# A change to a kernel

A Trainium2 kernel in Tile. Each change is traced through the code before it is run; then its result is given, and at the end why.

## The inputs

From the reference program:

~~~python
D_MODEL = 1024
BATCH = 1
SEQ = 4096
DEPTH = 1
CHUNK = 64
D_MIX = D_MODEL
SB_WIDTH = D_MIX // 2
SB_HEADS = 8
SB_HEAD_DIM = SB_WIDTH // SB_HEADS
SB_QBLOCK = 128
ML_WIDTH = D_MIX - SB_WIDTH
ML_HEADS = 4
ML_HEAD_DIM = ML_WIDTH // ML_HEADS
CONV_K = 4
N_IN = 4 * SB_WIDTH + 5 * ML_WIDTH + 2 * ML_HEADS
EPS = 1e-6
GATE_SCALE = 0.1
kernel_name = "hymba_stickbreaking_mlstm_block"
_drawn_inputs = setup_inputs
def setup_inputs(seed: int = 0) -> dict:
    key = jax.random.key(seed)
    ks = jax.random.split(key, 12)
    x = jax.random.normal(ks[0], (BATCH, SEQ, D_MODEL), jnp.float32)
    norm_g = 1.0 + 0.01 * jax.random.normal(ks[1], (DEPTH, D_MODEL), jnp.float32)
    col_scale = jnp.concatenate([jnp.ones((N_IN - 2 * ML_HEADS,), jnp.float32),
                                 jnp.full((2 * ML_HEADS,), GATE_SCALE, jnp.float32)])
    w_in = jax.random.normal(ks[2], (DEPTH, D_MODEL, N_IN), jnp.float32) * (D_MODEL ** -0.5) * col_scale
    b_igate = 0.1 * jax.random.normal(ks[3], (DEPTH, ML_HEADS), jnp.float32)
    b_fgate = (jnp.linspace(3.0, 6.0, ML_HEADS, dtype=jnp.float32)[None, :]
               + 0.01 * jax.random.normal(ks[4], (DEPTH, ML_HEADS), jnp.float32))
    conv_w = jax.random.normal(ks[5], (DEPTH, CONV_K, 2 * ML_WIDTH), jnp.float32) * (CONV_K ** -0.5)
    conv_b = 0.01 * jax.random.normal(ks[6], (DEPTH, 2 * ML_WIDTH), jnp.float32)
    head_norm_g = 1.0 + 0.01 * jax.random.normal(ks[7], (DEPTH, ML_WIDTH), jnp.float32)
    w_out = jax.random.normal(ks[8], (DEPTH, D_MIX, D_MODEL), jnp.float32) * (D_MIX ** -0.5)
    final_norm_g = 1.0 + 0.01 * jax.random.normal(ks[9], (D_MODEL,), jnp.float32)
    return {"x": x, "norm_g": norm_g, "w_in": w_in, "b_igate": b_igate, "b_fgate": b_fgate,
            "conv_w": conv_w, "conv_b": conv_b, "head_norm_g": head_norm_g,
            "w_out": w_out, "final_norm_g": final_norm_g}
def setup_inputs(seed=0):
    import zlib
    import numpy as np
    out = dict(_drawn_inputs(seed))
    spreads = {}
    factors = {'norm_g': 6.009,
     'b_igate': 200.0,
     'conv_b': 27.427,
     'head_norm_g': 200.0,
     'final_norm_g': 185.208}
    for name, (base, spread) in spreads.items():
        noise = np.random.default_rng([zlib.crc32(name.encode()), seed]).standard_normal(out[name].shape)
        drawn = base * np.exp(spread * noise) if base else spread * noise
        out[name] = __import__('jax').numpy.asarray(drawn.astype(out[name].dtype))
    for name, factor in factors.items():
        out[name] = (out[name] * factor).astype(out[name].dtype)
    return out
~~~

## The kernel

This version passes the check below. Parts that the changes do not touch are left out, as marked.

~~~python
from collections import defaultdict
from contextlib import ExitStack
import concourse.bass as bass
import concourse.tile as tile
from concourse import mybir
from concourse._compat import with_exitstack
from concourse.masks import make_identity
F32 = mybir.dt.float32
F32R = mybir.dt.float32r
F16 = mybir.dt.float16
I32 = mybir.dt.int32
AF = mybir.ActivationFunctionType
# ... lines 13 to 19 left out
NB = SEQ // 512
# ... lines 21 to 29 left out
T_SLOTS = 12
# ... lines 31 to 60 left out
def dense_pass(ctx, tc, x2, norm_g, win_k, wout_k, fn_g, out2, scr_u, scr_m, dram):
    nc = tc.nc
    V, G, A, PE, SP = nc.vector, nc.gpsimd, nc.scalar, nc.tensor, nc.sync
# ... lines 64 to 80 left out
    V.tensor_scalar(out=gk, in0=gp, scalar1=1.0 / SU, scalar2=None, op0=ALU.mult)
# ... lines 82 to 87 left out
    with tc.For_i(0, SB_H, 1) as h:
        for j, c0 in enumerate((C_SBQ, C_SBK, C_SBZ, C_SBV)):
            SP.dma_start(out=w4[:, j], in_=win_k[:, :, bass.ds(h * SB_D + c0, SB_D)])
# ... lines 91 to 110 left out
    G.iota(kpos, pattern=[[1, 512]], base=0, channel_multiplier=0, allow_small_or_imprecise_dtypes=True)
    qp0 = pl.tile([128, 1], F32, name="d_qp0")
    G.iota(qp0, pattern=[[0, 1]], base=0, channel_multiplier=1, allow_small_or_imprecise_dtypes=True)
# ... lines 114 to 127 left out
    with tc.For_i(0, SB_H // 2, 1) as pair:
        for odd in range(2):
# ... lines 130 to 132 left out
            with tc.For_i(0, NT, 1) as qb:
# ... lines 134 to 137 left out
                for kb in range(NB - 1, -1, -1):
                    PE.matmul(zps, qT, kT[:, kb * 512:(kb + 1) * 512], start=True, stop=True)
                    A.activation(out=bb, in_=zps, func=AF.Sigmoid, scale=-(SB_D ** -0.5))
                    A.activation(out=ss, in_=zps, func=AF.Sigmoid, scale=SB_D ** -0.5)
# ... lines 142 to 179 left out
        G.tensor_scalar(out=s1, in0=s1, scalar1=1.0 / DM, scalar2=EPS, op0=ALU.mult, op1=ALU.add)
        G.tensor_tensor(out=s1, in0=s1, in1=mh, op=ALU.pow)
        V.scalar_tensor_tensor(out=xt, in0=xt, scalar=s1, in1=fg, op0=ALU.mult, op1=ALU.mult)
        SP.dma_start(out=out2[bass.ds(i * 128, 128), :], in_=xt)
@with_exitstack
def main_pass(ctx, tc, x2, norm_g, win, win_k, b_ig, b_fg, conv_w, conv_b, hn_g, wout_k, fn_g,
              out2, scr_u, scr_m, scr_w, scr_M, scr_E, flag):
    nc = tc.nc
    V, G, A, PE, SP = nc.vector, nc.gpsimd, nc.scalar, nc.tensor, nc.sync
    const = ctx.enter_context(tc.tile_pool(name="const", bufs=1))
    wp = ctx.enter_context(tc.tile_pool(name="wp", bufs=1))
# ... lines 191 to 195 left out
    def ps_tile(tag, shape):
        nb = {"pj": 2, "zu": 3, "at": 1, "o": 2}[tag]
        return pp.tile(shape, F32, tag=tag, name="ps_" + tag, bufs=nb)
    PH = {"kl0": (2560, 1), "kl1": (2560, 1), "v": (2112, 5), "z": (2048, 4), "yx": (2048, 1),
          "bP": (2048, 2), "sA": (2048, 4), "ATh": (2048, 2), "ATl": (2048, 2), "O": (2048, 1),
# ... lines 201 to 204 left out
    def at(g, phase=None, fn=None):
        if phase is None:
            g, phase = g
        acts[g, phase].append(fn)
# ... lines 209 to 229 left out
    def split(h, l, src, eng_l=None):
        A.activation(out=h, in_=src, func=AF.Copy)
        (eng_l or V).tensor_tensor(out=l, in0=src, in1=h.bitcast(F32), op=ALU.subtract)
# ... lines 233 to 235 left out
    class Prep:
        def __init__(self, sid, pieces=None):
            self.sid, self.pieces = sid, pieces
        def top(self):
            m = sm.tile([128, 24], F32, tag="wm", name="wm")
            n = 0
            for r, _, _, _ in self.pieces:
                V.tensor_reduce(out=m[:, n:n + r.shape[1]], in_=r, op=ALU.max, axis=AX.X, apply_absolute_value=True)
                n += r.shape[1]
            mk = m[:, 0:n].rearrange("p (a k) -> p a k", k=KT)
            V.tensor_tensor(out=mk, in0=mk, in1=CT[:, 64:72].unsqueeze(1).to_broadcast([128, n // KT, KT]), op=ALU.mult)
            mx = sm.tile([128, 1], F32, tag="wx", name="wx")
            V.tensor_reduce(out=mx, in_=m[:, 0:n], op=ALU.max, axis=AX.X, apply_absolute_value=True)
            self.mb = sm.tile([128, 128], F32, tag="wmb", name="wmb")
            V.tensor_copy(out=self.mb, in_=mx[:, 0:1].to_broadcast([128, 128]))
        def scale(self):
            ps = ps_tile("zu", [128, 128])
            PE.transpose(ps, self.mb, idf)
            mx = sm.tile([128, 1], F32, tag="wx", name="wx")
            V.tensor_reduce(out=mx, in_=ps, op=ALU.max, axis=AX.X)
            V.tensor_scalar(out=mx, in0=mx, scalar1=1e-30, scalar2=1.0 / W_TOP, op0=ALU.max, op1=ALU.mult)
            V.reciprocal(out=SC[:, self.sid, 0:1], in_=mx)
            V.tensor_scalar(out=SC[:, self.sid, 1:2], in0=mx, scalar1=1.0 / SU, scalar2=None, op0=ALU.mult)
            self.gs = sm.tile([128, KT], F32, tag="wgs", name="wgs")
            V.tensor_scalar(out=self.gs, in0=CT[:, 64:72], scalar1=SC[:, self.sid, 0:1], scalar2=None, op0=ALU.mult)
        def split(self, engines):
            for (r, k0, h, l), e in zip(self.pieces, engines):
                self.mult(r, k0, e)
                A.activation(out=h, in_=r, func=AF.Copy)
                e.tensor_tensor(out=l, in0=r, in1=h, op=ALU.subtract)
        def mult(self, r, k0, e):
            kk, c = r.shape[1], r.shape[2]
            e.tensor_tensor(out=r, in0=r, in1=self.gs[:, k0:k0 + kk].unsqueeze(2).to_broadcast([128, kk, c]), op=ALU.mult)
        def mults(self):
            for r, k0, _, _ in self.pieces:
                self.mult(r, k0, G)
        def highs(self, dsts):
            self.pieces = [(r, k0) + tuple(d()) for (r, k0, _, _), d in zip(self.pieces, dsts)]
# ... lines 274 to 288 left out
    def w_raw(box, rawap):
# ... lines 290 to 292 left out
        box.append(r)
    def w_move(sid, c0, when, dsts):
        prep = Prep(sid)
        raws = [[] for _ in dsts]
        steps = (lambda: prep.top(), lambda: prep.scale(), lambda: prep.mults(), lambda: prep.highs(dsts), lambda: prep.lows())
        for i in range(len(dsts)):
            at(when[0], fn=lambda i=i: w_raw(raws[i], win_k[:, :, c0 + 128 * i:c0 + 128 * i + 128]))
        def begin():
            prep.pieces = [(r[0], 0, None, None) for r in raws]
        at((when[0][0], "post"), fn=begin)
        for w, fn in zip(when[1:], steps):
            at(w, fn=fn)
    def w_first(sid, dst, c0, tag, eng_l=G):
        pieces = []
        for j in range(2):
            r = ph_tile(tag, [128, 4, 128])
            SP.dma_start(out=r, in_=win_k[:, 4 * j:4 * j + 4, c0:c0 + 128])
            pieces.append((r, 4 * j, dst[:, 0, 4 * j:4 * j + 4, :], dst[:, 1, 4 * j:4 * j + 4, :]))
# ... lines 311 to 325 left out
        (eng_l or V).tensor_tensor(out=u[:, 1], in0=src, in1=u[:, 0], op=ALU.subtract)
        u_store(p)
    def x_in(p):
        t = us[p] = stage()
        SP.dma_start(out=t, in_=x2[p * 128:(p + 1) * 128, :])
    rnorm = {}
    def u_stats(p):
        t = us[p]
        ss = rnorm[p] = sm.tile([128, 1], F32, tag="ss", name="ss")
        ss2 = sm.tile([128, 2], F32, tag="ss2", name="ss2")
        for half in range(2):
            A.activation(out=ph_tile("yx", [128, 512]), in_=t[:, half * 512:(half + 1) * 512], func=AF.Square, scale=DM ** -0.5 / SU,
                         accum_out=ss2[:, half:half + 1])
        G.tensor_scalar(out=ss, in0=ss2[:, 0:1], scalar1=ss2[:, 1:2], scalar2=EPS / SU ** 2, op0=ALU.add, op1=ALU.add)
        G.tensor_tensor(out=ss, in0=ss, in1=mhalf[:, 0:1], op=ALU.pow)
    def u_scale(p):
        t = us[p]
        V.tensor_scalar(out=t, in0=t, scalar1=rnorm.pop(p), scalar2=None, op0=ALU.mult)
    ggrid = []
    def grid_consts():
        one = ph_tile("yx", [128, 32])
        gs = const.tile([128, 4, 32], F32R, name="gs")
        V.tensor_reduce(out=one, in_=idf.rearrange("p (a j) -> p j a", a=4), op=ALU.add, axis=AX.X)
        for a in range(4):
            V.tensor_copy(out=gs[:, a, :], in_=one)
        ggrid.append(gs)
# ... lines 352 to 358 left out
    def grid_stats(p):
        t = us[p].rearrange("p (k b i) -> p k b i", k=KT, b=4)
        ss4 = sm.tile([128, 4], F32, tag="ss4", name="ss4")
        for b in range(4):
            A.activation(out=ph_tile("yx", [128, KT, 32]), in_=t[:, :, b, :], func=AF.Square, scale=DM ** -0.5 / SU,
                         accum_out=ss4[:, b:b + 1])
        sq = gq4[p] = sm.tile([128, 2, 4], F32R, tag="sq", name="sq")
        G.tensor_copy(out=sq[:, 0, :], in_=ss4)
        G.tensor_tensor(out=sq[:, 1, :], in0=ss4, in1=sq[:, 0, :].bitcast(F32), op=ALU.subtract)
    def grid_sum(p):
        ps = ps_tile("zu", [128, 2, 4])
# ... lines 370 to 372 left out
        V.tensor_reduce(out=r4, in_=ps.rearrange("p e b -> p b e"), op=ALU.add, axis=AX.X)
        G.tensor_scalar(out=r4, in0=r4, scalar1=EPS / SU ** 2, scalar2=None, op0=ALU.add)
        G.tensor_tensor(out=r4, in0=r4, in1=mhalf, op=ALU.pow)
# ... lines 376 to 388 left out
    def u_T(p, half):
        t, u = us[p], u_of(p)
        ks = slice(4 * half, 4 * half + 4)
        ps = ps_tile("zu", [128, 4, 128])
# ... lines 393 to 396 left out
        V.tensor_tensor(out=u[:, 1, ks, :], in0=ps, in1=u[:, 0, ks, :], op=ALU.subtract)
# ... lines 398 to 401 left out
    def t_quantum(g, wt, B, finish):
        run(g, "pre")
        ps = ps_tile("pj", [128, 512])
# ... lines 405 to 412 left out
        run(g, "post")
    def n_mm(ps, p, w, c0, n, first, last, passes=None):
# ... lines 415 to 417 left out
        for j, (i, k) in enumerate(order):
            a, b = ops[i]
            PE.matmul(ps[:, c0:c0 + n], u[:, a, k, :], w[:, b, k, 0:n],
                      start=first and j == 0, stop=last and j == len(order) - 1)
    def sb_nat(sw, Q, i):
        ps = ps_tile("pj", [128, 512])
        n_mm(ps, 4 * Q + i, WN[sw], 0, 264 if sw == 0 else 256, True, True)
        fin_v(sw, 4 * Q + i, ps)
# ... lines 426 to 441 left out
    def sb_scales(s):
        for pair in range(2):
            q, k = (inv(WTS[s, f"{n}{pair}"]) for n in "qk")
            for j, f in enumerate((1.0, -1.0)):
                V.tensor_scalar(out=SX[:, s, pair, j:j + 1], in0=q, scalar1=f * SB_D ** -0.5 / S_QKV ** 2, scalar2=k,
                                op0=ALU.mult, op1=ALU.mult)
    def sb_zscales(s):
        for pair in range(2):
            V.tensor_scalar(out=SX[:, s, pair, 2:3], in0=inv(WTS[s, f"z{pair}"]), scalar1=1.0 / (S_QKV * S_A),
                            scalar2=inv(WNS[s]), op0=ALU.mult, op1=ALU.mult)
    def sb_carry(pair):
        G.tensor_copy(out=kh[:, 2 * pair:2 * pair + 2, 0:128], in_=kh[:, 2 * pair:2 * pair + 2, 512:640])
        G.tensor_copy(out=kl[pair][:, :, 0:128], in_=kl[pair][:, :, 512:640])
    def fin_z(sid, key, tag):
        def f(ps):
            t = ph_tile(tag, [128, 512])
            A.activation(out=t, in_=ps, func=AF.Sigmoid, scale=inv(sid))
            if key[0] == "sb":
                c = ph_tile("zc", [128, 512])
                A.activation(out=c, in_=ps, func=AF.Copy, scale=SX[:, key[1] // NB, key[2], 2:3])
# ... lines 462 to 466 left out
    def fin_q(pair):
        def f(ps):
            a, b = 2 * pair, 2 * pair + 1
            lo, hi = slice(0, 64), slice(64, 128)
            A.activation(out=qs[lo, a, :], in_=ps[lo], func=AF.Copy, scale=S_QKV)
            A.activation(out=qs[hi, b, :], in_=ps[hi], func=AF.Copy, scale=S_QKV)
            for d, e, h in ((hi, lo, a), (lo, hi, b)):
# ... lines 474 to 476 left out
    def fin_k(pair):
        def f(ps):
            a, b = 2 * pair, 2 * pair + 1
            lo, hi = slice(0, 64), slice(64, 128)
            for d, e, h in ((lo, hi, a), (hi, lo, b)):
                A.activation(out=kh[d, h, 128:640], in_=ps[d], func=AF.Copy, scale=S_QKV)
                SP.dma_start(out=kh[e, h, 128:640], in_=kh[d, h, 128:640])
            for e, odd, h in ((lo, 0, a), (hi, 1, b)):
# ... lines 485 to 487 left out
    def fin_v(s, p, ps, scale=S_QKV, gate_scale=None):
        t = ph_tile("v", [128, 4, 128], F16)
        src = ps[:, 0:256].rearrange("p (h d) -> p h d", h=4)
        A.activation(out=t[:, :, 0:64], in_=src, func=AF.Copy, scale=scale)
        V.scalar_tensor_tensor(out=t[:, :, 64:128], in0=src, scalar=scale, in1=t[:, :, 0:64],
                               op0=ALU.mult, op1=ALU.subtract)
        vt[p] = t
        if s == 0:
            V.tensor_scalar(out=GR[:, p % NT, :], in0=ps[:, 256:264], scalar1=gate_scale or inv(WNS[s]), scalar2=None, op0=ALU.mult)
    def s1(s, B, u):
        head, half = divmod(u, 2)
        pair, odd = divmod(head, 2)
        z = ps_tile("zu", [128, 2, 256])
# ... lines 501 to 504 left out
        b = ph_tile("bP", [128, 2, 256])
        sg = ph_tile("sA", [128, 2, 256])
        A.activation(out=b, in_=z, func=AF.Sigmoid, scale=SX[:, s, pair, 1:2])
        A.activation(out=sg, in_=z, func=AF.Sigmoid, scale=SX[:, s, pair, 0:1])
# ... lines 509 to 516 left out
        V.tensor_tensor_scan(out=bf, data0=bf, data1=D1[:, ::-1], initial=1.0, op0=ALU.mult, op1=ALU.max)
        G.tensor_tensor(out=sg[:, :, 0:255], in0=sg[:, :, 0:255], in1=b[:, :, 1:256], op=ALU.mult)
# ... lines 519 to 522 left out
    def s2(B, u):
# ... lines 524 to 526 left out
        ps = ps_tile("at", [128, 4, 128])
# ... lines 528 to 533 left out
        h = ph_tile("ATh", [128, 4, 128], F16)
        l = ph_tile("ATl", [128, 4, 128], F16)
        A.activation(out=h[:, i:, :], in_=ps[:, i:, :], func=AF.Copy, scale=S_A)
        V.scalar_tensor_tensor(out=l[:, i:, :], in0=ps[:, i:, :], scalar=S_A, in1=h[:, i:, :], op0=ALU.mult, op1=ALU.subtract)
        ust[B, u] = (h, l)
    otile = {}
    def av(s, head, blocks, first=False):
        o = otile[head]
        for (p, q, t, n) in blocks:
            if p < s * NT:
                continue
            q0 = q * 128
            PE.matmul(o[:, q0:q0 + 128 * n], vt[p][:, head, :], t, start=first, stop=False, skip_group_check=True)
# ... lines 547 to 557 left out
    def s3b(s, B, u):
        head, half = divmod(u, 2)
        if half == 0:
            hl = ust.pop((B, u))
            otile[head] = ps_tile("o", [128, 512])
# ... lines 563 to 572 left out
    def s_flush(B):
        sg = lastd.pop("d")
        ps = ps_tile("at", [128, 4, 128])
        PE.transpose(ps[:, 0, :], sg[:, 1, 128:256], idf)
        h = ph_tile("ATh", [128, 4, 128], F16)
        l = ph_tile("ATl", [128, 4, 128], F16)
        A.activation(out=h[:, 0, :], in_=ps[:, 0, :], func=AF.Copy, scale=S_A)
        V.scalar_tensor_tensor(out=l[:, 0, :], in0=ps[:, 0, :], scalar=S_A, in1=h[:, 0, :], op0=ALU.mult, op1=ALU.subtract)
# ... lines 581 to 584 left out
    def sb_out(s, B, head):
# ... lines 586 to 592 left out
        V.tensor_tensor(out=t[d], in0=o[d], in1=t[d], op=ALU.add)
        if odd:
            z = zs.pop(("sb", B, pair))
# ... lines 596 to 601 left out
    def gate_T(b, which):
        ps = ps_tile("zu", [4, 512])
# ... lines 604 to 613 left out
    def gate_e(b):
        A.activation(out=gt["fa"], in_=gt["fa"], func=AF.Exp, scale=-1.0)
# ... lines 616 to 620 left out
        V.tensor_tensor(out=fm, in0=fm, in1=fa, op=ALU.subtract)
# ... lines 622 to 627 left out
        V.tensor_tensor(out=a, in0=ir, in1=bb, op=ALU.subtract)
# ... lines 629 to 640 left out
        V.tensor_tensor(out=v3(R[0:4]), in0=mp[:, 4 * b:4 * b + 4].unsqueeze(2).to_broadcast([4, 4, 128]), in1=v3(M), op=ALU.subtract)
        V.tensor_tensor(out=v3(R[32:36]), in0=v3(a), in1=v3(M)[:, :, 127:128].to_broadcast([4, 4, 128]), op=ALU.subtract)
        V.scalar_tensor_tensor(out=R[64:68], in0=bb, scalar=-1.0, in1=M, op0=ALU.mult, op1=ALU.subtract)
# ... lines 644 to 647 left out
    def gate_cols(b):
        ps = ps_tile("zu", [128, 4, 128])
# ... lines 650 to 652 left out
        V.tensor_copy(out=COLS[:, 4 * b:4 * b + 4, :, :], in_=src[:, :, 1:4, 0:4])
    ys, mD, mE, mK, mC, mH, mvt = {}, {}, {}, {}, {}, {}, {}
    def fin_conv(sid, s, b, hh, isk):
        grp = (4 if isk else 0) + 2 * s + hh
        hl = halo[:, 2 * hh + isk, :]
        def f(ps):
# ... lines 659 to 663 left out
            A.activation(out=raw[:, 3:515], in_=ps, func=AF.Copy, scale=inv(sid))
            A.activation(out=y, in_=raw[:, 3:515], func=AF.Identity, scale=CT[:, 24 + grp:25 + grp], bias=CT[:, 32 + grp:33 + grp])
# ... lines 666 to 671 left out
    def fin_vo(sw, p, ps):
# ... lines 673 to 675 left out
        A.activation(out=t[:, 0:260].rearrange("p (h e) -> p h e", h=2)[:, :, 0:128],
                     in_=ps[:, 0:256].rearrange("p (h e) -> p h e", h=2), func=AF.Copy, scale=inv(WNS[sw]))
        A.activation(out=t[:, 260:516], in_=ps[:, 256:512], func=AF.Sigmoid, scale=inv(WBS[sw]))
# ... lines 679 to 681 left out
    def ml_load(s, b):
        for hh in range(2):
            h = 2 * s + hh
            mD[hh] = ph_tile("bP", [128, 4, 128])
            mE[hh] = ph_tile("sA", [128, 4, 128])
# ... lines 687 to 693 left out
        V.tensor_tensor(out=D, in0=D, in1=col(b, 2, h).to_broadcast([128, 4, 128]), op=ALU.subtract)
        G.affine_select(out=D, in_=D, pattern=[[0, 4], [1, 128]], base=0, channel_multiplier=-1,
                        compare_op=ALU.is_ge, fill=1e30)
    def ml_exp(hh):
        A.activation(out=mD[hh], in_=mD[hh], func=AF.Exp, scale=-1.0)
    def m1(s, b, hh):
        h = 2 * s + hh
        yq, yk = ys[hh, 0], ys[hh, 1]
        sc = ps_tile("zu", [128, 4, 128])
        kt = ps_tile("at", [128, 4, 128])
# ... lines 704 to 707 left out
        V.tensor_tensor(out=mD[hh], in0=sc, in1=mD[hh], op=ALU.mult)
        kw = ph_tile("ATh", [128, 4, 128])
        V.tensor_tensor(out=kw, in0=kt, in1=col(b, 0, h).to_broadcast([128, 4, 128]), op=ALU.mult)
# ... lines 711 to 713 left out
        V.tensor_copy(out=dec[hh], in_=mE[hh][:, :, 127])
        V.tensor_tensor(out=e, in0=e, in1=ys[hh, 0], op=ALU.mult)
    dec = [const.tile([128, 4], F32, name=f"dec{i}") for i in range(2)]
    def m2(s, b, hh, p0):
# ... lines 718 to 723 left out
        for half, tag in ((0, "o"), (1, "zu")):
            ps = ps_tile(tag, [128, 2, 130])
            for j in range(2):
                c = 2 * half + j
                PE.matmul(ps[:, j, :], mK[hh][:, c, :], vaug(p0 + c, hh), start=True, stop=True)
            for j in range(2):
                c = 2 * half + j
                V.scalar_tensor_tensor(out=C[:, c + 1, :], in0=C[:, c, :], scalar=dec[hh][:, c:c + 1], in1=ps[:, j, :],
                                       op0=ALU.mult, op1=ALU.add)
    def m3(s, b, hh, p0):
        h = 2 * s + hh
        H = ph_tile("ATl", [128, 4, 128])
        dn = sm.tile([128, 4], F32, tag="dn", name="dn")
        bs = sm.tile([128, 4, 6], F32, tag="bs", name="bs")
        mv = sm.tile([128, 4, 2], F32, tag="mv", name="mv")
        qe = mE[hh]
        tiles = []
        for half in range(2):
            ps = ps_tile("zu", [128, 2, 130])
            for j in range(2):
                c = 2 * half + j
                PE.matmul(ps[:, j, :], mD[hh][:, c, :], vaug(p0 + c, hh), start=True, stop=False)
                PE.matmul(ps[:, j, :], qe[:, c, :], mC[hh][:, c, :], start=False, stop=True)
            tiles.append(ps)
            A.activation(out=dn[:, 2 * half:2 * half + 2], in_=ps[:, :, 128], func=AF.Abs)
        V.tensor_tensor(out=dn, in0=dn, in1=COLS[:, 4 * b:4 * b + 4, 1, h], op=ALU.max)
        V.reciprocal(out=dn, in_=dn)
        for c in range(4):
            V.scalar_tensor_tensor(out=H[:, c, :], in0=tiles[c // 2][:, c % 2, 0:128], scalar=dn[:, c:c + 1],
                                   in1=mvt[p0 + c][:, 260 + hh * 128:388 + hh * 128], op0=ALU.mult, op1=ALU.mult)
        for c in range(4):
            V.bn_stats(out=bs[:, c, :], in_=H[:, c, :])
            V.bn_aggr(out=mv[:, c, :], in_=bs[:, c, :])
        rs = sm.tile([128, 4], F32, tag="rs", name="rs")
        G.tensor_scalar(out=rs, in0=mv[:, :, 1], scalar1=EPS, scalar2=None, op0=ALU.add)
        G.tensor_tensor(out=rs, in0=rs, in1=mhalf, op=ALU.pow)
        mH[hh] = (H, mv, rs)
    def m3b(hh):
        H, mv, rs = mH[hh]
        for c in range(4):
            V.tensor_scalar(out=H[:, c, :], in0=H[:, c, :], scalar1=mv[:, c, 0:1], scalar2=rs[:, c:c + 1],
                            op0=ALU.subtract, op1=ALU.mult)
    def m4(s, b, hh):
        h = 2 * s + hh
        H = mH[hh][0]
        ps = ps_tile("at", [128, 4, 128])
        for c in range(4):
            PE.transpose(ps[:, c, :], H[:, c, :], idf)
        z = zs.pop(("ml", hh))
        V.scalar_tensor_tensor(out=z, in0=ps.rearrange("p c l -> p (c l)"), scalar=CT[:, 96 + h:97 + h], in1=z,
                               op0=ALU.mult, op1=ALU.mult)
        mix_store(z, b, 4 + h)
    WT, WN, WB = {}, {}, {}
    WTS, WNS, WBS = {}, {}, {}
    def sb_cols(s):
        return {"z0": C_SBZ + 256 * s, "z1": C_SBZ + 256 * s + 128, "q0": C_SBQ + 256 * s, "q1": C_SBQ + 256 * s + 128,
                "k0": C_SBK + 256 * s, "k1": C_SBK + 256 * s + 128}
    def ml_cols(s):
        return {"z0": C_MZ + 256 * s, "z1": C_MZ + 256 * s + 128, "q0": C_MQ + 256 * s, "q1": C_MQ + 256 * s + 128,
                "k0": C_MK + 256 * s, "k1": C_MK + 256 * s + 128}
    ORD = ["z0", "z1", "q0", "k0", "q1", "k1"]
    ORD2 = ["q0", "k0", "q1", "k1", "z0", "z1"]
    def sb_g(B):
        return SB_SLOTS * B
    def ml_g(B):
        return SB_TOTAL + ML_SLOTS * B
    c_g = SB_TOTAL + ML_TOTAL
    def blk_g(Q):
        return sb_g(Q) if Q < 2 * NB else ml_g(Q - 2 * NB)
    for B in range(2 * NB):
        s = B // NB
        for u in range(8):
            g = sb_g(B) + 5 + u
            at(g, "pre", lambda s=s, B=B, u=u: s1(s, B, u))
            at(g, "mid", lambda B=B, u=u: s1b(B, u))
            at(g + 2, "pre", lambda B=B, u=u: s2(B, u))
            at(g + 3, "pre", lambda s=s, B=B, u=u: s3(s, B, u))
            at(g + 3, "mid", lambda s=s, B=B, u=u: s3b(s, B, u))
        nxt = (B + 1) % NB != 0
        for pair in range(2):
            g = sb_g(B) + 8 + 4 * pair
            if nxt:
                at(g, "mid", lambda pair=pair: sb_carry(pair))
# ... lines 807 to 813 stand in the diff
    at(g + 3, "pre", lambda: s_flush2(2 * NB - 1))
    for p in range(4, 128 + 4):
        Q, i = divmod(p, 4)
        gq = blk_g(Q - 1)
        if p < NT:
            if Q == 1:
                at(gq + i, "pre", lambda p=p: x_in(p))
                at(gq + 1 + i, "pre", lambda p=p: (u_stats(p), u_scale(p)))
                gu = gq + i + 3
                at(gu, "pre", lambda p=p: u_T(p, 0))
                at(gu, "mid", lambda p=p: u_T(p, 1))
                at(gu, "post", lambda p=p: u_store(p))
            else:
                gu = gq + 2 * i
                at(gu - 7, "pre", lambda p=p: x_grid(p))
                at(gu - 5, "mid", lambda p=p: grid_stats(p))
                at(gu - 3, "pre", lambda p=p: grid_sum(p))
                at(gu - 2, "mid", lambda p=p: grid_scale(p))
                at(gu - 1, "pre", lambda p=p: grid_T(p))
                at(gu + 1, "pre", lambda p=p: u_split(p, V if p % 2 else G))
        elif p < 128:
            at(gq + 1 + i, "pre", lambda p=p: u_load(p))
    for b in range(NB):
        g = sb_g(NB + b)
        at(g, "pre", lambda b=b: gate_T(b, 0))
        at(g + 1, "pre", lambda b=b: gate_T(b, 1))
        at(g + 2, "mid", lambda b=b: gate_e(b))
        at(g + 4, "pre", lambda b=b: gate_ln(b))
        at(g + 4, "mid", lambda: G.memset(R, 0.0))
        at(g + 5, "pre", lambda b=b: gate_rows(b))
        at(g + 6, "pre", lambda b=b: gate_max(b))
        at(g + 7, "mid", lambda b=b: gate_args(b))
        at(g + 10, "mid", lambda b=b: gate_exp(b))
        at(g + 11, "pre", lambda b=b: gate_cols(b))
    for B in range(2 * NB):
        s, b = divmod(B, NB)
        g = ml_g(B)
        p0 = 4 * (2 * NB + B)
        at(g + 5, "post", lambda s=s, b=b: ml_load(s, b))
        for hh in range(2):
            at(g + 6 + hh, "post", lambda s=s, b=b, hh=hh: ml_prep(s, b, hh))
            at(g + 7 + hh, "mid", lambda hh=hh: ml_exp(hh))
            at(g + 7 + hh, "mid", lambda hh=hh: m_qe(hh))
            at(g + 8 + hh, "post", lambda s=s, b=b, hh=hh: m1(s, b, hh))
            at(g + 10 + hh, "pre", lambda s=s, b=b, hh=hh, p0=p0: m2(s, b, hh, p0))
            at(g + 11 + hh, "mid", lambda s=s, b=b, hh=hh, p0=p0: m3(s, b, hh, p0))
            at(g + 12 + hh, "mid", lambda hh=hh: m3b(hh))
            at(g + 14 + hh, "pre", lambda s=s, b=b, hh=hh: m4(s, b, hh))
    def dst_T(key):
        def f():
            WT[key] = wt_tile()
            return WT[key][:, 0], WT[key][:, 1]
        return f
    def dst_N(store, sw, tag, i):
        def f():
            if sw not in store:
                store[sw] = wn_tile(tag)
            return [store[sw][:, j, :, 128 * i:128 * i + 128] for j in range(2)]
        return f
    for name in ORD:
        WTS[0, name] = new_sid()
    WNS[0] = new_sid()
    def steps(g, *offs):
        return [(g + o, ph) for o, ph in offs]
    for sw in range(1, 4):
        cols = sb_cols(sw) if sw < 2 else ml_cols(sw - 2)
        sb = sw < 3
        for i, name in enumerate(ORD):
            gi = blk_g(NB * sw - 7 + i)
            WTS[sw, name] = new_sid()
            if sb:
                when = steps(gi, (0, "pre"), (1, "pre"), (2, "mid"), (3, "post"), (7, "mid"), (7, "post"))
            else:
                when = steps(gi, (4, "pre"), (5, "mid"), (6, "mid"), (6, "post"), (8, "pre"), (8, "post"))
            w_move(WTS[sw, name], cols[name], when, [dst_T((sw, name))])
        gi = blk_g(NB * sw - 1)
# ... lines 890 to 903 stand in the diff
    def total_top(src, n, top, out_scale, out_back, back):
        ps = ps_tile("zu", [128, 8])
        PE.matmul(ps[:, 0:n], ones, src, start=True, stop=True)
        mx = sm.tile([128, 1], F32, tag="wx", name="wx")
        V.tensor_reduce(out=mx, in_=ps[:, 0:n], op=ALU.max, axis=AX.X)
        V.tensor_scalar(out=mx, in0=mx, scalar1=1e-30, scalar2=1.0 / top, op0=ALU.max, op1=ALU.mult)
        V.reciprocal(out=out_scale, in_=mx)
        V.tensor_scalar(out=out_back, in0=mx, scalar1=back, scalar2=None, op0=ALU.mult)
    def wo_top(i):
        box = []
        def ld():
            r = stage()
            SP.dma_start(out=r, in_=wout_k[:, i, :])
            box.append(r)
        at(g3 + 2 * i, "pre", ld)
        at(g3 + 2 * i + 1, "mid", lambda: V.tensor_reduce(out=wom[:, i:i + 1], in_=box.pop(), op=ALU.max, axis=AX.X,
                                                         apply_absolute_value=True))
    for i in range(KT):
        wo_top(i)
    at(g3 + 17, "pre", lambda: total_top(wom, 8, M_TOP, SO[:, 0:1], SO[:, 1:2], 1.0))
    TW = []
    def tw_alloc():
        for _ in range(3):
            TW.append([wp.tile([128, 4, 512], F16, tag="wT", name="wT", bufs=T_SLOTS) for _ in range(2)])
        t = wp.tile([128, 2, 4, 512], F16, tag="wna", name="wna", bufs=2)
        TW.append([t[:, 0], t[:, 1]])
    at(g3 + 17, "post", tw_alloc)
    def wo_build(j, g):
        w, ops, tmp = [], {}, {}
        def ld():
            for k in (j, 4 + j):
                r = stage()
                SP.dma_start(out=r, in_=wout_k[:, k, :])
                w.append(r)
        def scale(i):
            A.activation(out=w[i], in_=w[i], func=AF.Copy, scale=SO[:, 0:1])
            ops.update({0: w[0][:, 0:512]} if i == 0 else {2: w[1][:, 0:512], 4: w[1][:, 512:1024]})
        def combine(i):
            b11, b12, b21, b22 = w[0][:, 0:512], w[0][:, 512:1024], w[1][:, 0:512], w[1][:, 512:1024]
            t = stage()
            if i == 0:
                t1, t2 = t[:, 0:512], t[:, 512:1024]
                G.tensor_tensor(out=t1, in0=b12, in1=b11, op=ALU.subtract)
                G.tensor_tensor(out=t2, in0=b22, in1=t1, op=ALU.subtract)
                ops.update({1: t1, 3: t2})
            else:
                t3, t4 = t[:, 0:512], t[:, 512:1024]
                G.tensor_tensor(out=t3, in0=b22, in1=b12, op=ALU.subtract)
                G.tensor_tensor(out=t4, in0=b21, in1=ops[3], op=ALU.subtract)
                ops.update({5: t3, 6: t4})
        def parts(o):
            if o < 4:
                return TW[o][0][:, j, :], TW[o][1][:, j, :]
            if o not in tmp:
                if o == 6:
                    tmp[o] = wp.tile([128, 2, 512], F16, tag="kh", name="wo6")
                else:
                    tmp[o] = ph_tile(("O", "zc")[o - 4], [128, 2, 512], F16)
            return tmp[o][:, 0, :], tmp[o][:, 1, :]
        def high(os):
            for o in os:
                A.activation(out=parts(o)[0], in_=ops[o], func=AF.Copy)
        def low(os):
            for o in os:
                h, l = parts(o)
                G.tensor_tensor(out=l, in0=ops[o], in1=h, op=ALU.subtract)
        def put():
            for o in (4, 5, 6):
                SP.dma_start(out=scr_w[o - 4, :, :, j, :], in_=tmp[o])
        at(g, "pre", ld)
        at(g + 3, "pre", lambda: scale(0))
        at(g + 4, "pre", lambda: scale(1))
        at(g + 5, "post", lambda: combine(0))
        at(g + 6, "mid", lambda: combine(1))
        at(g + 5, "mid", lambda: high((0, 2, 4)))
        at(g + 7, "pre", lambda: high((1, 3)))
        at(g + 7, "mid", lambda: high((5, 6)))
        for o, gw in (((0, 2), (6, "post")), ((4, 1), (7, "mid")), ((3, 5), (8, "pre")), ((6,), (8, "mid"))):
            at(g + gw[0], gw[1], lambda o=o: low(o))
        at(g + 10, "pre", put)
    for j in range(4):
        wo_build(j, g3 + 20 + ML_SLOTS * j)
    def tw_load(o):
# ... lines 987 to 989 left out
        TW.append(t)
# ... lines 991 to 1004 left out
    def m_load(p):
        mt[p] = []
        for i in (2 * p, 2 * p + 1):
# ... lines 1008 to 1012 left out
            for j in range(2):
                t = ph_tile("zv"[p % 2], [128, 4, 128])
                SP.dma_start(out=t, in_=scr_m[i, :, 4 * j:4 * j + 4, :])
                mt[p].append(t)
# ... lines 1017 to 1026 left out
    def m_scale(p, js):
        for j in js:
            A.activation(out=mt[p][j], in_=mt[p][j], func=AF.Copy, scale=un[p][:, 4:5])
    def m_combine(p):
# ... lines 1031 to 1034 left out
        else:
            s1, s3, s2, s4 = (ph_tile("sA", [128, 4, 128]) for _ in range(4))
        G.tensor_tensor(out=s1, in0=a21, in1=a22, op=ALU.add)
        G.tensor_tensor(out=s2, in0=s1, in1=a11, op=ALU.subtract)
        G.tensor_tensor(out=s4, in0=a12, in1=s2, op=ALU.subtract)
        G.tensor_tensor(out=s3, in0=a11, in1=a21, op=ALU.subtract)
# ... lines 1041 to 1058 left out
        V.scalar_tensor_tensor(out=t, in0=ps, scalar=un[p][:, 5:6], in1=t, op0=ALU.mult, op1=ALU.add)
    def c_square(p, i, half):
# ... lines 1061 to 1063 left out
        A.activation(out=ph_tile("kl0", [128, 512]), in_=xt[t][:, half * 512:(half + 1) * 512], func=AF.Square, scale=DM ** -0.5,
# ... lines 1065 to 1068 left out
    def c_step(p, o):
        if o == 0:
            cps[p] = [ps_tile(tag, [128, 512]) for tag in ("pj", "o", "zu")]
# ... lines 1072 to 1096 left out
        G.tensor_scalar(out=ss, in0=ss2[:, 0:1], scalar1=ss2[:, 1:2], scalar2=EPS, op0=ALU.add, op1=ALU.add)
        G.tensor_tensor(out=ss, in0=ss, in1=mhalf[:, 0:1], op=ALU.pow)
# ... lines 1099 to 1103 left out
            V.scalar_tensor_tensor(out=hsl, in0=hsl, scalar=ss, in1=fng[half], op0=ALU.mult, op1=ALU.mult)
            if i == NT - 1:
                SP.dma_start(out=out2[i * 128:(i + 1) * 128, half * 512:(half + 1) * 512], in_=hsl)
        if i < NT - 1:
            SP.dma_start(out=out2[i * 128:(i + 1) * 128, :], in_=t)
    seq = []
    for p in range(NP):
        seq += [(p, 0), (p - 1, 6)] if p else [(p, 0)]
        seq += [(p, o) for o in ((1, 2, 3, 4, 5) if p < NP - 1 else (1, 3, 2, 5, 4, 6))]
    where = {po: n for n, po in enumerate(seq)}
    def atp(t, fn):
        at(c_g + t // 2, "mid" if t % 2 else "pre", fn)
    for p in range(NP):
        t0 = where[p, 0]
        for i in (2 * p, 2 * p + 1):
            atp(t0 - 5, lambda i=i: x_load(i))
        atp(t0 - 15, lambda p=p: m_load(p))
        atp(t0 - 12, lambda p=p: m_top(p, (0, 1)))
        atp(t0 - 10, lambda p=p: m_top(p, (2, 3)))
        atp(t0 - 8, lambda p=p: m_bound(p))
        atp(t0 - 7, lambda p=p: m_scale(p, (2, 3)))
        atp(t0 - 6, lambda p=p: m_scale(p, (0, 1)))
        atp(t0 - 6, lambda p=p: m_combine(p))
        atp(t0 - 5, lambda p=p: m_high(p, (0, 2, 6)))
        atp(t0 - 3, lambda p=p: m_high(p, (1, 3)))
        atp(t0 - 2, lambda p=p: m_high(p, (4, 5)))
        atp(t0 - 2, lambda p=p: m_low(p, (0, 1)))
        atp(t0 - 1, lambda p=p: m_low(p, (2, 3)))
        atp(t0, lambda p=p: m_low(p, (4, 5, 6)))
        n = where[p, 4] + 1 if p == NP - 1 else where[p, 5] + 1
        atp(n, lambda p=p: c_norm(2 * p))
        atp(n + 1, lambda p=p: c_out(2 * p))
        n = where[p, 6] + 1
        atp(n, lambda p=p: c_norm(2 * p + 1))
        atp(n + 1, lambda p=p: c_out(2 * p + 1))
    with tc.manual_schedule():
        x_in(0)
        crow = ph_tile("O", [128, 3, 128])
        A.dma_start(out=crow[0:8, 0, :], in_=norm_g[0].rearrange("(g p) -> g p", p=128))
        G.memset(mhalf, -0.5)
        A.activation(out=mp[:, 0:1], in_=mhalf[0:4, 0:1], func=AF.Square)
        make_identity(nc, idf)
        pn = WN[0] = wn_tile("wna")
        for name in ORD:
            WT[0, name] = wt_tile()
        vraw = wp.tile([128, KT, 264], F32, tag="wna", name="vraw", bufs=2)
        for j in range(2):
            SP.dma_start(out=vraw[:, 4 * j:4 * j + 4, 0:256], in_=win_k[:, 4 * j:4 * j + 4, C_SBV:C_SBV + 256])
        SP.dma_start(out=vraw[:, :, 256:264], in_=win_k[:, :, C_G:C_G + 8])
        x_in(1)
        pv = Prep(WNS[0], [])
        V.memset(acc, 0.0)
        G.memset(D1, 0.0)
        G.memset(ones, 1.0)
        G.memset(D1[:, 255:256], 1.0)
        V.memset(mp[:, 0:1], 0.0)
        V.memset(R, 0.0)
        def consts(j, n, c):
            ps = ps_tile("zu", [128, 128])
            PE.transpose(ps[:, 0:n], crow[0:n, j, :], idf[0:n, 0:n])
            V.tensor_copy(out=CT[:, c:c + n], in_=ps[:, 0:n])
        def wfill(name, tag):
            return w_first(WTS[0, name], WT[0, name], sb_cols(0)[name], tag)
        u32 = {}
        def u_first(p):
            t, u = us.pop(p), u_of(p)
            u32[p] = wt_tile().rearrange("p a k t -> p (a k t)").bitcast(F32).rearrange("p (k t) -> p k t", k=KT)
            for half in range(2):
                ks = slice(4 * half, 4 * half + 4)
                ps = ps_tile("zu", [128, 4, 128])
                for k in range(4):
                    c = (4 * half + k) * 128
                    PE.transpose(ps[:, k, :], t[:, c:c + 128], idf)
                if half:
                    A.activation(out=u32[p][:, ks, :], in_=ps, func=AF.Copy)
                else:
                    V.tensor_copy(out=u32[p][:, ks, :], in_=ps)
        def u_parts(p, eng):
            u = u_of(p)
            A.activation(out=u[:, 0], in_=u32[p], func=AF.Copy)
# ... lines 1184 to 1191 stand in the diff
            fin_v(0, p, vps.pop(p), SV[:, 0:1], 1.0 / SU)
        def v_top():
            m = sm.tile([128, 24], F32, tag="wm", name="wm")
            V.tensor_reduce(out=m[:, 0:KT], in_=vraw, op=ALU.max, axis=AX.X, apply_absolute_value=True)
            mx = sm.tile([128, 1], F32, tag="wx", name="wx")
            V.tensor_reduce(out=mx, in_=m[:, 0:KT], op=ALU.max, axis=AX.X)
            pv.mb = sm.tile([128, 128], F32, tag="wmb", name="wmb")
            V.tensor_copy(out=pv.mb, in_=mx[:, 0:1].to_broadcast([128, 128]))
        def v_scale():
            pv.scale()
            V.tensor_scalar(out=SV, in0=SC[:, WNS[0], 0:1], scalar1=S_QKV, scalar2=None, op0=ALU.mult)
        def gk(k0):
            return CT[:, 64 + k0:68 + k0].unsqueeze(2).to_broadcast([128, 4, 264])
        warm = ps_tile("o", [128, 512])
        for i in range(WARM):
            PE.matmul(warm[:, 0:128], idf, idf, start=True, stop=True)
# ... lines 1208 to 1253 stand in the diff
        sb_zero(0)
        sb_zero(1)
        SP.dma_start(out=crow[0:32, 1, :], in_=conv_w[0].rearrange("t (g p) -> (t g) p", p=128))
        SP.dma_start(out=crow[32:40, 1, :], in_=conv_b[0].rearrange("(g p) -> g p", p=128))
# ... lines 1258 to 1275 stand in the diff
        at(10, "post", lambda: G.tensor_tensor(out=pn[:, 1], in0=vraw, in1=pn[:, 0], op=ALU.subtract))
        def const_rest():
            consts(1, 40, 0)
            consts(2, 4, 96)
            grid_consts()
            kc = CT[:, 0:40].rearrange("p (t g) -> p t g", t=5)[:, :, 4:8]
            V.tensor_scalar(out=kc, in0=kc, scalar1=128.0 ** -0.5, scalar2=None, op0=ALU.mult)
        at(4, "mid", const_rest)
        for Q in range(4 * NB):
            g = blk_g(Q)
            sw = Q // NB
            b = Q % NB
            if sw < 2:
                sid = {name: WTS[sw, name] for name in ORD}
                fin = {"z0": fin_z(sid["z0"], ("sb", Q, 0), "z"), "z1": fin_z(sid["z1"], ("sb", Q, 1), "z"),
                       "q0": fin_q(0), "q1": fin_q(1), "k0": fin_k(0), "k1": fin_k(1)}
                order = ORD if Q else ORD2
            else:
                s = sw - 2
                sid = {name: WTS[sw, name] for name in ORD}
                fin = {"z0": fin_z(sid["z0"], ("ml", 0), "zml"), "z1": fin_z(sid["z1"], ("ml", 1), "zml"),
                       "q0": fin_conv(sid["q0"], s, b, 0, 0), "k0": fin_conv(sid["k0"], s, b, 0, 1),
                       "q1": fin_conv(sid["q1"], s, b, 1, 0), "k1": fin_conv(sid["k1"], s, b, 1, 1)}
                order = ORD if Q == 2 * NB else ORD2
            for i, name in enumerate(order):
                t_quantum(g + (i if Q else 2 + i), WT[sw, name], Q, fin[name])
            if Q == 0:
                continue
            if sw < 2:
                for i in range(4):
                    gi = g + 6 + i // 2
                    run(gi, "pre" if i % 2 == 0 else "mid")
                    sb_nat(sw, Q, i)
                    if i % 2:
                        run(gi, "post")
            else:
                for i in range(4):
                    gi = g + 6 + i
                    run(gi, "pre")
                    ps = ps_tile("pj", [128, 512])
                    n_mm(ps, 4 * Q + i, WN[sw], 0, 256, True, True)
                    run(gi, "mid")
                    n_mm(ps, 4 * Q + i, WB[sw], 256, 256, True, True)
                    fin_vo(sw, 4 * Q + i, ps)
                    run(gi, "post")
        at(c_g + 2, "post", load_fng)
        def flag_max(src, dst, n):
            pt = ps_tile("zu", [n, src.shape[0]])
            PE.transpose(pt, src, idf[0:src.shape[0], 0:src.shape[0]])
            V.tensor_reduce(out=dst, in_=pt, op=ALU.max, axis=AX.X)
        at(c_g + 8, "mid", lambda: flag_max(acc, accT, 2))
        at(c_g + 9, "mid", lambda: flag_max(accT, flag, 1))
        for n, (p, o) in enumerate(seq):
            run(c_g + n // 2, "mid" if n % 2 else "pre")
            c_step(p, o)
            if n % 2:
                run(c_g + n // 2, "post")
        for g in range(c_g + len(seq) // 2, c_g + len(seq) // 2 + 4):
            for phase in ("pre", "mid", "post"):
                run(g, phase)
        assert not acts, list(acts)[:10]
_INS = ["x", "norm_g", "w_in", "b_igate", "b_fgate", "conv_w", "conv_b", "head_norm_g", "w_out", "final_norm_g"]
_OUTS = [((1, 4096, 1024), "float32")]
def kernel(**inputs):
    import numpy as _np
    import concourse.bacc as _bacc
    import concourse.tile as _tile
    from concourse import mybir as _mybir
    from concourse.bass_utils import run_bass_kernel_spmd as _run
    nc = _bacc.Bacc("TRN2", target_bir_lowering=False, num_devices=1)
    arrays, args = {}, []
    for name in _INS:
        a = _np.ascontiguousarray(inputs[name])
        arrays[f"in_{name}_dram"] = a
        args.append(nc.dram_tensor(f"in_{name}_dram", a.shape, _mybir.dt.from_np(a.dtype), kind="ExternalInput").ap())
    for i, (shape, dtype) in enumerate(_OUTS):
        dt = _mybir.dt.from_np(_np.dtype(dtype))
        args.append(nc.dram_tensor(f"out_{i}_dram", shape, dt, kind="ExternalOutput").ap())
    with _tile.TileContext(nc) as tc:
        hymba_kernel(tc, *args)
# ... lines 1356 to 1358 left out
~~~

## The check

Each version is built for the chip and then run in the instruction-level simulator with its race detector on. The run must end, and the outputs must be finite and agree with the reference within bounds. A version can fail by a data race, a semaphore race, a deadlock, NaN or inf, wrong values, a read of memory that it has not written, or a refusal by the build. The simulator fills memory that was never written with NaN and refuses most reads of bytes that still belong to an earlier tile. Tile gives a tile its slot at its first write; tiles of one tag take their slots in the order in which the code first writes them, while other ready work may be reordered; a deadlock over slots is found when the kernel is built. The race detector takes semaphore waits and drains, with what follows from them, as order. Queue order serves between TensorE's matmuls and transposes, except in the row-tile case below; on another engine it does not order a compute instruction's write after an earlier compute instruction's read, whatever the distance. It also counts as data races, when nothing orders them, two engines on one PSUM bank and 32-partition quadrant, reads included; two matmuls from different row tiles of one tiling mode into one bank and quadrant; and two Pool instructions in which different Q7 cores both read or both write the same 16 partitions, the cores being counted from each operand's start partition. A wait on an engine's compute instruction covers its earlier compute instructions. Most reads of SBUF or PSUM bytes last written under another tensor's name are refused, padding included.

## Change 1, to the kernel above

~~~diff
--- before.py
+++ after.py
@@ -807,7 +807,6 @@
             elif B + 1 < 2 * NB:
                 at(g, "mid", lambda pair=pair: sb_zero(pair))
     at(sb_g(0) + 4, "pre", lambda: sb_scales(0))
-    at(sb_g(0) + 5, "post", lambda: sb_zscales(0))
     at(sb_g(NB) - 1, "post", lambda: (sb_scales(1), sb_zscales(1)))
     g = sb_g(2 * NB) + 5
     at(g + 1, "mid", lambda: s_flush(2 * NB - 1))
@@ -890,14 +889,18 @@
         nx = gi + (SB_SLOTS if sb else ML_SLOTS)
         c0 = C_SBV + 256 * sw if sw < 2 else C_MV + 256 * (sw - 2)
         WNS[sw] = new_sid()
-        w_move(WNS[sw], c0, steps(gi, (-1, "pre"), (1, "pre"), (2, "mid"), (2, "post"), (4, "mid"), (4, "post")),
+        when = ((-1, "pre"), (1, "pre"), (2, "mid"), (2, "post"), (4, "mid"), (4, "post"))
+        if not sb:
+            when = ((3, "pre"), (5, "mid"), (6, "mid"), (6, "post"), (8, "pre"), (8, "post"))
+        w_move(WNS[sw], c0, steps(gi, *when),
                [dst_N(WN, sw, "wna", i) for i in range(2)])
         if sw > 1:
             c0 = C_MO + 256 * (sw - 2)
             WBS[sw] = new_sid()
-            hi = (4, "mid") if sw == 2 else (2, "pre")
-            lo = (4, "post") if sw == 2 else (2, "mid")
-            w_move(WBS[sw], c0, steps(nx, (-2, "pre"), (-1, "mid"), (0, "mid"), (0, "post"), hi, lo),
+            when = ((-2, "pre"), (-1, "mid"), (0, "mid"), (0, "post"), (4, "mid"), (4, "post"))
+            if not sb:
+                when = ((-3, "pre"), (-1, "pre"), (-1, "post"), (0, "pre"), (4, "pre"), (4, "mid"))
+            w_move(WBS[sw], c0, steps(nx, *when),
                    [dst_N(WB, sw, "wnb", i) for i in range(2)])
     gl = ml_g(2 * NB - 1)
     g3 = ml_g(NB)
@@ -1184,8 +1187,8 @@
             eng.tensor_tensor(out=u[:, 1], in0=u32[p], in1=u[:, 0], op=ALU.subtract)
             u_store(p)
         vps = {}
-        def v_mm(p):
-            ps = vps[p] = ps_tile("pj", [128, 512])
+        def v_mm(p, tag):
+            ps = vps[p] = ps_tile(tag, [128, 512])
             for k in range(KT):
                 PE.matmul(ps[:, 0:264], u32[p][:, k, :], vraw[:, k, :], start=(k == 0), stop=(k == KT - 1))
         def v_fin(p):
@@ -1208,46 +1211,43 @@
         u_stats(0)
         u_scale(0)
         consts(0, KT, 64)
-        u_first(0)
-        u_stats(1)
-        x_in(2)
-        qk = [wfill("q0", "ATh")]
-        x_in(3)
-        qk += [wfill("k0", "ATl"), wfill("q1", "bP"), wfill("k1", "sA")]
         V.tensor_tensor(out=vraw[:, 0:4], in0=vraw[:, 0:4], in1=gk(0), op=ALU.mult)
         G.tensor_tensor(out=vraw[:, 4:8], in0=vraw[:, 4:8], in1=gk(4), op=ALU.mult)
+        u_first(0)
+        x_in(2)
+        x_in(3)
+        qk = [wfill("q0", "ATh"), wfill("k0", "ATl"), wfill("q1", "bP"), wfill("k1", "sA")]
+        u_stats(1)
         u_scale(1)
-        v_mm(0)
+        v_mm(0, "pj")
+        u_stats(2)
         u_first(1)
+        u_scale(2)
         v_top()
-        u_stats(2)
-        v_mm(1)
+        v_mm(1, "pj")
+        u_stats(3)
+        u_first(2)
+        u_scale(3)
         v_scale()
+        v_mm(2, "o")
         v_fin(0)
-        u_scale(2)
-        u_first(2)
-        u_stats(3)
+        u_first(3)
+        qk[0].top()
         v_fin(1)
-        qk[0].top()
+        u_parts(0, G)
+        u_parts(1, G)
         run(0, "pre")
-        v_mm(2)
+        v_mm(3, "o")
         run(0, "mid")
         run(0, "post")
+        qk[0].scale()
+        qk[0].split([V, V])
+        v_fin(2)
+        u_parts(2, V)
+        u_parts(3, G)
+        qk[1].top()
+        v_fin(3)
         run(1, "pre")
-        qk[0].scale()
-        u_scale(3)
-        u_first(3)
-        qk[0].split([G, V])
-        u_parts(0, V)
-        u_parts(1, V)
-        v_fin(2)
-        qk[1].top()
-        v_mm(3)
-        qk[1].scale()
-        qk[1].split([G, V])
-        u_parts(2, V)
-        v_fin(3)
-        u_parts(3, V)
         run(1, "mid")
         run(1, "post")
         sb_alloc()
@@ -1258,18 +1258,21 @@
         SP.dma_start(out=crow[0:4, 2, :], in_=hn_g[0].rearrange("(g p) -> g p", p=128))
         SP.dma_start(out=gb[:, 0:1], in_=b_ig.rearrange("o h -> h o"))
         SP.dma_start(out=gb[:, 1:2], in_=b_fg.rearrange("o h -> h o"))
-        qk[2].top()
-        at(2, "mid", qk[2].scale)
-        at(2, "mid", lambda: qk[2].split([G, V]))
-        at(2, "post", qk[3].top)
-        at(3, "mid", qk[3].scale)
-        at(3, "mid", lambda: qk[3].split([G, V]))
+        at(2, "mid", qk[1].scale)
+        at(2, "mid", lambda: qk[1].split([V, V]))
+        at(2, "mid", qk[2].top)
+        at(3, "mid", qk[2].scale)
+        at(3, "mid", lambda: qk[2].split([G, V]))
+        at(3, "mid", qk[3].top)
+        at(4, "pre", qk[3].scale)
+        at(4, "pre", lambda: qk[3].split([G, V]))
         for i, name in enumerate(("z0", "z1")):
             box = []
-            at(2, "pre", lambda i=i, name=name, box=box: box.append(wfill(name, ("ATh", "ATl")[i])))
-            at(3 + i, "post" if i == 0 else "pre", lambda box=box: box[0].top())
-            at(4 + i, "mid", lambda box=box: box[0].scale())
-            at(4 + i, "mid", lambda box=box: box[0].split([G, V]))
+            at(2, "post", lambda i=i, name=name, box=box: box.append(wfill(name, ("ATh", "ATl")[i])))
+            at(4 + i, "mid" if i == 0 else "pre", lambda box=box: box[0].top())
+            at(5 + i, "pre", lambda box=box: box[0].scale())
+            at(5 + i, "pre", lambda box=box: box[0].split([G, V]))
+        at(6, "pre", lambda: sb_zscales(0))
         vs = vraw.rearrange("p k c -> p (k c)")
         at(8, "mid", lambda: G.tensor_scalar(out=vs, in0=vs, scalar1=SC[:, WNS[0], 0:1], scalar2=None, op0=ALU.mult))
         at(10, "pre", lambda: A.activation(out=pn[:, 0], in_=vraw, func=AF.Copy))
~~~

### Trace

1. The diff, hunk by hunk.
- Hunk 1 drops the registration of `sb_zscales(0)` at slot 5 "post". It touches `SX[:, 0, pair, 2:3]`. The line for `sb_scales(0)` above it stays.
- Hunk 2 moves the `w_move` steps of `WNS[3]` and `WBS[3]`. It touches tags wm, wx, wmb, wgs, wna, wnb.
- Hunk 3 gives `v_mm` a PSUM tag argument.
- Hunk 4 reorders the prologue: `u_first`, `u_stats`, `v_mm`, `u_parts` and the q0 and k0 preparations. It touches PSUM tags pj and o, the wT slots, and `SC`.
- Hunk 5 moves the `top`, `scale` and `split` of k0, q1, k1, z0, z1 to later slots. It fills z0 and z1 at slot 2 "post" and registers `sb_zscales(0)` at slot 6 "pre".

2. Hunk 2, sw = 1 and 2: `sb = sw < 3` is true for both. `WNS` keeps (-1, 1, 2, 2, 4, 4). `WBS[2]` keeps (-2, -1, 0, 0) and (4 "mid"), (4 "post"), its former `hi` and `lo`. Nothing changes for these two.

3. Hunk 2, sw = 3: gi = blk_g(23). `WNS[3]` loads at gi+3, top gi+5 "mid", scale gi+6 "mid", mults gi+6 "post", highs gi+8 "pre", lows gi+8 "post". A block of the second half runs ten slots (six quanta, then `gi = g + 6 + i`), so with a pitch of ten, nx is gi+10. `WN[3]` is first read at nx+6. `WBS[3]` loads at nx-3 = gi+7, top gi+9 "pre", scale gi+9 "post", mults nx, highs nx+4 "pre", lows nx+4 "mid", with first use nx+6. Each weight is written before its use, and the two `mb` lifetimes, 5 to 6 and 9 to 9, do not overlap. The value of ML_SLOTS and the staging tag of `w_raw` are in lines left out, so the exact pitch and slots cannot be counted.

4. Hunk 3, PSUM: `v_mm(0, "pj")` and `v_mm(1, "pj")` take both pj slots. `v_mm(2, "o")` and `v_mm(3, "o")` use the two o slots, one of which `warm` held. Could a missing release block? `v_fin(0)` and `v_fin(1)` come before the first quantum, and `v_fin(2)`, `v_fin(3)` come before `run(1, "pre")`, while "o" is next wanted by `s3b` at slot 8. Each output is 264 fp32, 1056 bytes, within a 2 KiB bank. The lifetimes fit.

5. Hunk 4, order of values: `consts(0, KT, 64)` precedes both `vraw` products by `gk`, and both precede `v_mm(0)`. `u_first(p)` precedes each `v_mm(p)`, and `u_scale(p)` precedes each `u_first(p)`. `v_scale()` precedes every `v_fin`, so `SV` exists. `v_top` to `v_scale` closes its `mb` before `qk[0].top()`, and `qk[0].scale()` comes before `qk[1].top()`. The wT tag carries six weights and four `u32` tiles, ten of T_SLOTS = 12. No read here precedes its writer.

6. Hunk 5, weights against quanta. For Q = 0 the order is ORD2 at slots 2 to 7: q0 2, k0 3, q1 4, k1 5, z0 6, z1 7. The splits are q0 in the prologue, k0 at 2 "mid", q1 at 3 "mid", k1 at 4 "pre", z0 at 5 "pre", z1 at 6 "pre". Each falls before its quantum.

7. Hunk 5, raw tiles. z0 and z1 are filled in ATh and ATl, two slots each, at 2 "post". The q0 pieces in ATh were finished by the prologue split, and the k0 pieces in ATl at 2 "mid". `s2` first wants ATh and ATl at slot 7, after the z splits at 5 and 6. bP (q1, done 3 "mid") and sA (k1, done 4 "pre") are free for `s1` at slot 5. The slot order holds.

8. Hunk 5, `sb_zscales(0)` at 6 "pre". Does it come after z1's scale in that list? The loop registers z1's `scale` and `split` at (4+1)+1 = 6 "pre" first, and the line `at(6, "pre", lambda: sb_zscales(0))` follows the loop. `fin_z` for z0 reads `SX[..., 2:3]` at the end of quantum 6. The moved line is in place, provided a list runs in registration order.

9. Does it? The body of `run` is left out, but `at` does `acts[g, phase].append(fn)`, and the passing version registers `qk[2].scale` then `qk[2].split` at the same (2, "mid"), where `split` reads the `gs` that `scale` creates. Only registration order works for that pair.

10. `sb_scales(0)`, which also reads the scales, was not moved. Its line is `at(sb_g(0) + 4, "pre", lambda: sb_scales(0))`, with `sb_g(0)` = 0, so the key is (4, "pre"). It is registered before the `manual_schedule` block opens. For pair 0 it reads `inv` of q0 and k0; for pair 1, of q1 and k1.

11. Writers: q0's `scale` runs in the prologue, k0's at 2 "mid", q1's (`qk[2]`) at 3 "mid". k1's is `qk[3].scale`, formerly at 3 "mid", now `at(4, "pre", qk[3].scale)`. That is the same key as `sb_scales(0)`, registered later, so it runs after it.

12. Is there another writer of k1's entry? `Prep.scale` writes `SC[:, self.sid, 1:2]`, the back-scale that `inv(sid)` serves by its use on PSUM results; `inv` itself is left out. k1 has its own `new_sid()`. Among the printed prologue fills (`acc`, `D1`, `ones`, `mp`, `R`, `mhalf`) there is none of `SC`. A fill in the left-out lines would turn the outcome into wrong values, since `SX` for pair 1 is never recomputed for s = 0.

13. Can scheduling rescue it? Dependencies follow traced order: the reading V op is issued first and the later V write becomes a write after that read. So at slot 4 `V.tensor_scalar(out=SX[:, s, pair, j:j + 1], in0=q, ..., scalar2=k)` takes bytes never written, NaN in the simulator. `SX[:, 0, 1, 0:2]` then scales both Sigmoid activations of `s1` for heads 2 and 3, from slot 9.

14. Weighing: the PSUM tags, weights, raw slots and z scales close. The read of k1's back-scale before `qk[3].scale` is certain on every schedule and comes early. The forecast is a read of never-written memory; the NaN it carries is the next nearest label.

Verdict before the run: it reads memory that it has not written, or goes out of bounds (chance of passing: 4 in 100).

### Result

The version read memory that it had not written, or went out of bounds.

~~~text
RuntimeError: Attempt to read data for sbuf tensor SC_87 (id: 7) accessed memory that's uninitialized
~~~

## Trying a fix

Steps 10 to 13 found it: `SC_87` is the `SC` tile, and the unwritten bytes are k1's back-scale, read by `sb_scales(0)` ahead of `qk[3].scale` in list (4, "pre"). The number 87 and id 7 only identify the tensor. The reader has to follow that writer.

~~~diff
--- before.py
+++ after.py
@@ -807,5 +807,5 @@
             elif B + 1 < 2 * NB:
                 at(g, "mid", lambda pair=pair: sb_zero(pair))
-    at(sb_g(0) + 4, "pre", lambda: sb_scales(0))
+    at(sb_g(0) + 4, "mid", lambda: sb_scales(0))
     at(sb_g(NB) - 1, "post", lambda: (sb_scales(1), sb_zscales(1)))
     g = sb_g(2 * NB) + 5
~~~

At (4, "mid") all four scales, the last from (4, "pre"), are written, and the first `s1` reads `SX` only at (5, "pre"). The move adds no tile and no PSUM use. `sb_zscales(0)` already follows z1's scale. The build got past slot allocation, so the remaining risk is a race or wrong value later, for instance in the moved `WNS[3]` and `WBS[3]` steps. That risk is small. Chance of passing: 90 in 100.

The patched version passed the check.

The run confirms the cause; the patched version was not run on a chip. The message names only the tensor, and the body of `inv` is left out. That the unwritten bytes are k1's back-scale is read from `Prep.scale`, and it is borne out by the pass, since only the place of `sb_scales(0)` differs. Moving the one line cures the fault: the read now follows its writer, and no part of the change is given up. `sb_scales(0)` only moves one phase later. Registering it at (4, "pre") after the line `at(4, "pre", qk[3].scale)` would serve too. No run tested the hunk for `WNS[3]` and `WBS[3]` alone.

## Why change 1 failed

Most reads of SBUF, this one of `SC` included, need an earlier write of the same bytes; the rule is the simulator's. Before the change k1's scale ran at (3, "mid"), in an earlier phase list than `sb_scales(0)`, so the order of registration within (4, "pre") did not matter.

A chip would be harmed too (not run): the code gives `SX[:, 0, 1, 0:2]` no later rewrite for s = 0, so the sigmoids of heads 2 and 3 would use whatever SBUF held.

The trace in hindsight. The forecast was right. Steps 10 to 13 decided it.

One step is loose: step 1 counts k0's `top` among what hunk 5 moves to later slots, but `qk[1].top()` stays in the prologue (hunk 4) and only k0's `scale` and `split` move to slot 2; the outcome does not depend on it. The recount agrees: 264 fp32 are 1056 bytes, six weights and four `u32` tiles make ten of 12, and head 2, the first of heads 2 and 3, starts at slot 5 + 4 = 9.

Step 9 inferred the registration order of `run` from a passing pair, its body being left out, and step 12 left open a fill of `SC` in lines not printed. The failure and the pass of the patched version, which differs only in the phase of `sb_scales(0)`, bear out both. Step 3's slot count assumed a pitch of ten; the pass shows no fault there but does not prove the pitch.

To carry over. When a producer is moved to another slot of a hand-made schedule, list every consumer of its result, unmoved ones included, and where both share a slot and phase compare the order of registration.
